# A change to a kernel

A Trainium2 kernel in raw Bass. Each change is traced through the code before it is run; then its result is given, and at the end why.

## The inputs

From the reference program:

~~~python
D_MODEL = 1024
BATCH = 1
SEQ = 1024
DEPTH = 1
DEC_BATCH = 1
DEC_SEQ = 32
PAST_LEN = 2048
CHUNK = 64
N_META = 16
D_LRU = 512
LRU_BLOCKS = 8
LRU_BLOCK = D_LRU // LRU_BLOCKS
CONV_W = 4
LRU_C = 8.0
MLSTM_HEADS = 4
MLSTM_HEAD_DIM = 128
D_MLSTM = MLSTM_HEADS * MLSTM_HEAD_DIM
D_MIX = D_LRU + D_MLSTM
D_IN = 2 * D_LRU + 4 * D_MLSTM + 2 * MLSTM_HEADS
PEER_HEADS = 8
PEER_KEYS = 128
PEER_EXPERTS = PEER_KEYS * PEER_KEYS
PEER_QDIM = 256
PEER_HALF = PEER_QDIM // 2
PEER_TOPK = 16
PEER_BLOCK = 128
EPS = 1e-6
kernel_name = 'hymba_rglru_mlstm_peer_stream_step'
~~~

The reference program's inputs, by name, type and shape:

~~~text
x_prompt: float32 [1, 1024, 1024]
x_sample: float32 [1, 32, 1024]
state_conv: float32 [1, 1, 3, 512]
state_lru: float32 [1, 1, 512]
state_mlstm_c: float32 [1, 1, 4, 128, 128]
state_mlstm_n: float32 [1, 1, 4, 128]
state_mlstm_m: float32 [1, 1, 4]
meta_tokens: float32 [16, 1024]
w_in: float32 [1, 1024, 3080]
b_gates: float32 [1, 8]
conv_w: float32 [1, 4, 512]
conv_b: float32 [1, 512]
lru_wa: float32 [1, 8, 64, 64]
lru_ba: float32 [1, 512]
lru_wx: float32 [1, 8, 64, 64]
lru_bx: float32 [1, 512]
lru_lambda: float32 [1, 512]
mlstm_norm: float32 [1, 512]
w_out: float32 [1, 1024, 1024]
norm_mix: float32 [1, 1024]
norm_ffn: float32 [1, 1024]
peer_wq: float32 [1, 1024, 2048]
peer_keys1: float32 [1, 128, 128]
peer_keys2: float32 [1, 128, 128]
peer_u: float32 [1, 16384, 1024]
peer_v: float32 [1, 16384, 1024]
norm_final: float32 [1024]
~~~

## The kernel

This version passes the check below. Parts that the changes do not touch are left out, as marked.

~~~python
import numpy as np
import concourse.bass as bass
from concourse import mybir
from contextlib import ExitStack
D_MODEL = 1024
SEQ = 1024
SAMPLE = 32
META = 16
D_LRU = 512
HEADS = 4
HEAD = 128
CONV_W = 4
D_IN = 2 * D_LRU + 4 * HEADS * HEAD + 2 * HEADS
PEER_HEADS = 8
TOPK = 16
P = 128
CM = D_MODEL // P
FT = D_LRU // P
BLOCKS = SEQ // P
EPS = 1e-6
GELU_CUBIC = 0.044715
# ... lines 22 to 28 stand in the diff
HEAD_TICKS = TOPK
BLOCK_TICKS = PEER_HEADS * HEAD_TICKS
QUERY_TICKS = 5
T_QUERY = 1
# ... lines 33 to 41 left out
T_CHUNK = 74
T_OUT = 91
T_NORM2 = 105
T_QUERY0 = 110
# ... lines 46 to 48 left out
MIXER_LEAD = 3
def spread(ap, axis, n):
    shape = list(ap.shape)
    shape[axis] = n
    return ap.to_broadcast(shape)
def is_count(v, number):
    return isinstance(v, int) and v == number
def program(nc, x_prompt, x_sample, meta, w_in, vecs, conv_w, b_gates, lru_wa, lru_wx, w_out, ffn_row, final_row,
            wq, keys, peer_u, peer_v, conv0, lru0, c0, m0, y_prompt, y_sample, conv_out, lru_out, c_out, m_out):
    fp32, u32 = mybir.dt.float32, mybir.dt.uint32
    ALU, ACT, AX = mybir.AluOpType, mybir.ActivationFunctionType, mybir.AxisListType
    ctx = ExitStack()
    with ctx:
        def sb(name, shape, dt=fp32):
            return ctx.enter_context(nc.sbuf_tensor(name, shape, dt))
        def sem(name):
            return ctx.enter_context(nc.semaphore(name))
# ... lines 66 to 69 left out
        keysT = sb("keysT", [P, 2, P])
# ... lines 71 to 75 left out
        ident = sb("ident", [P, P])
        mask = sb("mask", [P, P])
        rep = sb("rep", [P, SAMPLE])
# ... lines 79 to 81 left out
        neg = sb("neg", [P, 2 * FT])
        nbf = sb("nbf", [HEADS, 1])
# ... lines 84 to 96 stand in the diff
        xl = sb("xl", [P, FT, CONV_W - 1 + P])
        G = sb("G", [P, FT, P])
# ... lines 99 to 115 left out
        eh = sb("eh", [P, 2, TOPK])
# ... lines 117 to 127 left out
        q2 = G
# ... lines 129 to 135 left out
        choice_s = [ring[:, QUERY_SLOTS, 0:256], ring[:, QUERY_SLOTS, 256:512]]
        rowbuf = {"xl": rows_s[:, 0:512], "k": rows_s[:, 512:1024], "gates": temps_s[:, 768:768 + 2 * HEADS],
                  "gl": ring[:, QUERY_SLOTS, 0:512], "q": ring[:, QUERY_SLOTS, 512:1024]}
        BOTH = SAMPLE + META
# ... lines 140 to 146 stand in the diff
            return b[:, :].rearrange("p (f t) -> p f t", f=FT)
        def pair(b):
            return b[:, 0:2 * (HEAD + 1)].rearrange("p (h e) -> p h e", h=2)
        s_small = sem("s_small")
        s_rows_bc = sem("s_rows_bc")
        s_state_in = sem("s_state_in")
        s_win = [sem(f"s_win{g}") for g in range(7)]
        s_wout = sem("s_wout")
        s_x = sem("s_x")
        s_wq = [sem("s_wq0"), sem("s_wq1")]
        s_wq_s = [sem(f"s_wq_s{r}") for r in range(QUERY_SLOTS)]
        s_row = [sem(f"s_row{r}") for r in range(RING)]
        s_y_out = sem("s_y_out")
        s_state_out = sem("s_state_out")
        s_zero = sem("s_zero")
        s_blocks = sem("s_blocks")
        s_const = sem("s_const")
        s_pool = sem("s_pool")
        s_setup = sem("s_setup")
        s_setup_e, s_setup_l, s_setup_a = sem("s_setup_e"), sem("s_setup_l"), sem("s_setup_a")
# ... lines 167 to 173 stand in the diff
        s_gl_ps, s_gl, s_gl_arg, s_gl_exp = sem("s_gl_ps"), sem("s_gl"), sem("s_gl_arg"), sem("s_gl_exp")
        s_ri_ps, s_ri_exp, s_r, s_a, s_m2, s_mult, s_lru = (sem(f"s_{n}") for n in ("ri_ps", "ri_exp", "r", "a", "m2", "mult", "lru"))
        s_q_ps, s_q, s_k_ps, s_k, s_v_ps, s_v = (sem(f"s_{n}") for n in ("q_ps", "q", "k_ps", "k", "v_ps", "v"))
        s_g_ps, s_fneg, s_fabs, s_fln, s_mrow, s_rows = (sem(f"s_{n}") for n in ("g_ps", "fneg", "fabs", "fln", "mrow", "rows"))
        s_dg, s_cols_ps, s_cols, s_bc_ps, s_qd, s_wmask, s_w = (sem(f"s_{n}") for n in ("dg", "cols_ps", "cols", "bc_ps", "qd", "wmask", "w"))
        s_kt_ps, s_kw, s_s_ps, s_p, s_num_ps, s_num, s_c_ps, s_c = (sem(f"s_{n}") for n in ("kt_ps", "kw", "s_ps", "p", "num_ps", "num", "c_ps", "c"))
        s_o_ps, s_o, s_hsq, s_hrs, s_ym, s_ym_ps, s_ymT = (sem(f"s_{n}") for n in ("o_ps", "o", "hsq", "hrs", "ym", "ym_ps", "ymT"))
        s_out_ps, s_h2, s_rstd2, s_xn2, s_x2_ps, s_x2 = (sem(f"s_{n}") for n in ("out_ps", "h2", "rstd2", "xn2", "x2_ps", "x2"))
        s_qp_ps, s_q2, s_score, s_topk, s_gmax, s_gate, s_sel = (sem(f"s_{n}") for n in ("qp_ps", "q2", "score", "topk", "gmax", "gate", "sel"))
        s_qs_tile, s_qrow, s_qs_ps, s_q2s, s_score_s = (sem(f"s_{n}") for n in ("qs_tile", "qrow", "qs_ps", "q2s", "score_s"))
        s_rows_ps, s_rowbuf = sem("s_rows_ps"), sem("s_rowbuf")
        s_pool_turn, s_dve_turn, s_sp_turn = sem("s_pool_turn"), sem("s_dve_turn"), sem("s_sp_turn")
        s_dve, s_act = sem("s_dve"), sem("s_act")
        def streams_before(b):
            return 0 if b is None else b + 1
        def experts_before(b):
            return 0 if b is None else b * P + SAMPLE
        def heads_before(b):
            return 0 if b is None else b * PEER_HEADS + SAMPLE // TOPK
        def n_experts(b):
            return SAMPLE if b is None else P
# ... lines 195 to 212 stand in the diff
            return 1 if is_count(v, 0) or is_count(v, 1) else v
        def tokens_of(v, n):
            return slice(SAMPLE, SAMPLE + n) if is_count(v, 1) else slice(0, n)
# ... lines 216 to 219 left out
        def _(sp):
            w_cols = w_in.rearrange("(c p) n -> p c n", p=P)
            def load_win(g):
                lo, hi = 512 * g, min(512 * g + 512, D_IN)
                sp.dma_start(win[:, :, lo:hi], w_cols[:, :, lo:hi]).then_inc(s_win[g], 16)
# ... lines 225 to 263 left out
            for half in range(2):
                lo = half * 64
# ... lines 266 to 294 left out
        def _(pool):
            pool.memset(wa[:, :, :], 0.0).then_inc(s_zero, 1)
            pool.memset(wx[:, :, :], 0.0).then_inc(s_zero, 1)
            pool.memset(ident[:, :], 0.0).then_inc(s_pool, 1)
            pool.memset(mask[:, :], 0.0).then_inc(s_pool, 1)
            pool.memset(rep[:, :], 0.0).then_inc(s_pool, 1)
            pool.memset(ones4[:, :], 1.0).then_inc(s_const, 1)
            pool.memset(eps[:, :], EPS).then_inc(s_const, 1)
            pool.memset(vt[:, :, HEAD:HEAD + 1], 1.0).then_inc(s_const, 1)
            pool.iota(iota[:, :], pattern=[[1, TOPK]], base=0, channel_multiplier=0,
                      allow_small_or_imprecise_dtypes=True).then_inc(s_const, 1)
            pool.wait_ge(s_pool, 3)
            pool.affine_select(out=ident[:, :], in_=ident[:, :], compare_op=ALU.not_equal, fill=1.0, base=0,
                               pattern=[[-1, P]], channel_multiplier=1).then_inc(s_const, 1)
            pool.affine_select(out=mask[:, :], in_=mask[:, :], compare_op=ALU.is_ge, fill=MASKED, base=0,
                               pattern=[[1, P]], channel_multiplier=-1).then_inc(s_const, 1)
            for q in range(COPIES):
# ... lines 312 to 323 stand in the diff
                    if b is None and which == U and e == QUERY_SLOTS:
                        pool.wait_ge(s_sel, SAMPLE // TOPK)
# ... lines 326 to 346 stand in the diff
                return nc.tensor.matmul(out, lhsT, rhs, start=start, stop=stop)
            def project(out, lo, width, n):
                for c in range(CM):
                    last = mm(out, win[:, c, lo:lo + width], xT[:, c, 0:n], start=c == 0, stop=c == CM - 1)
# ... lines 351 to 355 left out
            def project_part(v, n, b, lo, part, name):
# ... lines 357 to 360 left out
                if part == FT - 1:
                    pe.wait_ge(s_rowbuf, rows_count(name))
                    mine = tokens_of(v, n)
# ... lines 364 to 376 stand in the diff
                        pe.wait_ge(s_xn, projected(v))
                        m = BOTH if is_count(v, 0) else n
# ... lines 379 to 381 left out
                if tick - T_XL in PARTS:
                    f = PARTS.index(tick - T_XL)
                    if f == 0:
                        pe.wait_ge(s_win[0], 16)
                        pe.wait_ge(s_xt, projected(v))
                        if looped(v):
                            pe.wait_ge(s_topk, 2 + (w - 1) * PEER_HEADS)
                    last = project_part(v, n, bA, 0, f, "xl")
                    if f == FT - 1:
# ... lines 391 to 396 stand in the diff
                        project_rows(bB[0:BOTH, 0:2 * HEADS], D_IN - 2 * HEADS, 2 * HEADS, BOTH)
                if tick == T_GATES + 1:
                    if n == P:
                        last = project(bB[0:HEADS, P:P + n], D_IN - HEADS, HEADS, n)
                    else:
                        pe.wait_ge(s_rowbuf, rows_count("gates"))
                        mine = tokens_of(v, n)
# ... lines 404 to 430 left out
                if tick == T_LRU:
                    if is_count(v, 0):
# ... lines 433 to 438 stand in the diff
                        last = mm(by4(bB)[:, f, 0:n], wx[:, f, :], xc[:, f, 0:n])
                    last.then_inc(s_ri_ps, 1)
                if full and tick - T_V in WIDE_PARTS:
# ... lines 442 to 458 left out
                if tick == T_V + 1:
                    if full:
# ... lines 461 to 466 stand in the diff
                if full and tick - T_O in WIDE_PARTS:
                    part = WIDE_PARTS.index(tick - T_O)
# ... lines 469 to 488 left out
                if full and tick == T_CHUNK + 7:
                    pe.wait_ge(s_qd, w + 1)
                    pe.wait_ge(s_p, w + 1)
                    for f in range(HEADS):
                        out = pair(bank[f // 2])[0:n, f % 2, :]
# ... lines 494 to 500 stand in the diff
                    pe.wait_ge(s_lru, v + 1)
                    if full:
# ... lines 503 to 514 left out
                if tick - T_OUT in OUT_PARTS:
# ... lines 516 to 522 left out
                    for half in range(2):
                        last = mm(bank[half][0:n, :], y, wout[:, c, 512 * half:512 * half + 512], start=c == 0, stop=c == CM - 1)
                    if c == CM - 1:
# ... lines 526 to 531 stand in the diff
            def query(b, head, step):
                half, part = divmod(step, 2)
                if not 0 <= step < 4:
                    return
                ft = 2 * head + half
                if part == 0:
# ... lines 538 to 541 left out
                    pe.wait_ge(s_wq[half], b * 128 + 16 * head + 16)
                    for c in range(CM):
# ... lines 544 to 553 stand in the diff
                    if ft == 0:
                        pe.wait_ge(s_x2, 1)
                    pe.wait_ge(s_wq_s[ft % QUERY_SLOTS], ft // QUERY_SLOTS * 16 + 16)
                    group, at = divmod(ft, 2 * COPIES)
                    q, half = divmod(at, 2)
# ... lines 559 to 574 left out
            def take_up(b):
                n = n_experts(b)
                pe.wait_ge(s_h2, streams_before(b) + 1)
                if b is None:
                    pe.wait_ge(s_topk, 2)
                else:
                    pe.wait_ge(s_acc_out, streams_before(b))
# ... lines 582 to 632 stand in the diff
            def link(ins):
                count[0] += 1
                ins.then_inc(s_act, 1)
                act.wait_ge(s_act, count[0])
# ... lines 637 to 639 left out
            def a(out, in_, func, **kw):
                return nc.scalar.activation(out, in_, func, **kw)
# ... lines 642 to 644 left out
            def rows_out(b, width, name):
                act.wait_ge(s_rows_ps, rows_count(name))
                a(rowbuf[name][0:BOTH, :], b[0:BOTH, 0:width], ACT.Copy).then_inc(s_rowbuf, 1)
            def mixer(v, w, n, full, tick):
# ... lines 649 to 766 left out
            def query(b, head, step):
                half = (step - 1) // 2
# ... lines 769 to 776 left out
            def query_sample(tick):
                for group in range(2):
# ... lines 779 to 781 left out
                    if tick == T_SAMPLE_Q + 8 * group + 10:
                        act.wait_ge(s_qs_ps, group + 1)
                        a(q2_s[:, :, :], acc[:, 512 * group + 256:512 * group + 512].rearrange("p (f t) -> p f t", f=2),
                          ACT.Copy).then_inc(s_q2s, 1)
                    if tick == T_SAMPLE_Q + 8 * group + 15:
                        weigh(PEER_HEADS - 2 + group, group + 1)
            def take_over(b):
# ... lines 789 to 793 left out
                else:
                    act.wait_ge(s_dot, experts_before(b))
                    last = a(xcur[:, :], xn[:, :], ACT.Copy)
                last.then_inc(s_xcur, 1)
# ... lines 798 to 810 stand in the diff
                y = xn[0:n, :]
                link(a(y, acc[0:n, :], ACT.Square, accum_out=stat[0:n, 6:7]))
                a(y, acc[0:n, :], ACT.Copy).then_inc(s_acc_out, 1)
                rstd(n, 6, D_MODEL).then_inc(s_rstd_y, 1)
# ... lines 815 to 825 stand in the diff
            a(sp_t[:, 2, :], sp_t[:, 1, :], ACT.Ln, bias=1.0).then_inc(s_setup_l, 1)
            for tick in range(T_MIXER, BLOCK_TICKS):
                mixer(0, 0, SAMPLE, True, tick)
            take_over(None)
# ... lines 830 to 870 stand in the diff
            count = [0]
            def link(ins):
                count[0] += 1
                ins.then_inc(s_dve, 1)
                dve.wait_ge(s_dve, count[0])
                return ins
# ... lines 877 to 881 left out
            tt, ts, stt = dve.tensor_tensor, dve.tensor_scalar, dve.scalar_tensor_tensor
            def setup():
                dve.wait_ge(s_small, 64)
                link(ts(sp_t[:, 0, :], vec[:, lam], -1.0, None, ALU.mult))
                stt(sp_t[:, 1, :], sp_t[:, 0, :], -1.0, sp_t[:, 0, :], ALU.mult, ALU.max).then_inc(s_setup_a, 1)
# ... lines 887 to 917 left out
            def choose(scores, temps, hh, chosen, step):
                less, sums = temps
                mine = slice(TOPK * hh, TOPK * hh + TOPK)
                if step == 0:
                    top16(scores[0], less[:, 0:P], tops[:, 0, :], topi[:, 0, :])
                if step == 1:
                    top16(scores[1], less[:, P:2 * P], tops[:, 1, :], topi[:, 1, :])
                    tt(sums.rearrange("p (a b) -> p a b", a=TOPK), spread(tops[:, 0, :].unsqueeze(2), 2, TOPK),
                       spread(tops[:, 1, :].unsqueeze(1), 1, TOPK), ALU.add).then_inc(s_topk, 1)
                if step == 2:
                    dve.wait_ge(s_topk, chosen)
# ... lines 929 to 931 left out
                if step == 3:
                    ts(ci[:, 1, :], ci[:, 0, :], 4, None, ALU.logical_shift_right)
                    link(ts(ci[:, 2, :], ci[:, 0, :], TOPK - 1, None, ALU.bitwise_and))
# ... lines 935 to 941 stand in the diff
                    return
                if step == 0:
# ... lines 944 to 955 stand in the diff
                    if 0 <= step < 5:
                        if step == 0:
                            dve.wait_ge(s_score_s, group + 1)
                        pair_of = [acc[:, 512 * group + P * half:512 * group + P * half + P] for half in range(2)]
                        choose(pair_of, choice_s, PEER_HEADS - 2 + group, group + 1, step)
            def mixer(v, w, n, full, tick):
# ... lines 962 to 1042 left out
                if tick == T_V + 7:
                    dve.wait_ge(s_kt_ps, v + 1)
                    dve.wait_ge(s_cols, v + 1)
                    mine = tokens_of(v, n)
# ... lines 1047 to 1052 left out
                if full and tick == T_CHUNK + 5:
                    dve.wait_ge(s_w, w + 1)
                    dve.wait_ge(s_s_ps, w + 1)
                    tt(t3[0:n, :, 0:n], t3[0:n, :, 0:n], by4(bC)[0:n, :, 0:n], ALU.mult).then_inc(s_p, 1)
                if full and tick == T_CHUNK + 9:
# ... lines 1058 to 1064 left out
                    for b in range(2):
                        last = tt(t1[0:n, 2 * b:2 * b + 2, :], pair(bank[b])[0:n, :, 0:HEAD],
                                  spread(den[0:n, 2 * b:2 * b + 2].unsqueeze(2), 2, HEAD), ALU.mult)
                    last.then_inc(s_num, 1)
                if full and tick == T_CHUNK + 10:
# ... lines 1070 to 1076 stand in the diff
                    last.then_inc(s_c, 1)
                if not full:
# ... lines 1079 to 1083 left out
                if tick == T_CHUNK + 14:
                    link(tt(t1[0:n, :, :], t1[0:n, :, :], sigo[0:n, :, :], ALU.mult))
                    dve.wait_ge(s_hrs, w + 1)
                    tt(t1[0:n, :, :], t1[0:n, :, :], spread(hstat[0:n, :].unsqueeze(2), 2, HEAD), ALU.mult).then_inc(s_ym, 1)
# ... lines 1088 to 1098 left out
            def dot(b, e):
                slot, arrived = row_of(0, b, e)
# ... lines 1101 to 1105 left out
            def gelu_arg(b, g):
                first = column(b, TOPK * g)
# ... lines 1108 to 1116 left out
            def coefficients(b, g):
                dve.wait_ge(s_gexp, heads_before(b) + g + 1)
                link(ts(gl_a[:, :], gl_a[:, :], 1.0, None, ALU.add))
                link(dve.reciprocal(gl_a[:, :], gl_a[:, :]))
                tt(coef[:, column(b, TOPK * g):column(b, TOPK * g) + TOPK], gl_a[:, :], gl_b[:, :], ALU.mult).then_inc(s_coef, 1)
            def dots_of(b, e):
                dot(b, e)
                if e % TOPK == TOPK - 1:
                    gelu_arg(b, e // TOPK)
            def finish(b):
                n = n_experts(b)
                dve.wait_ge(s_rstd_y, streams_before(b) + 1)
                y = xn[0:n, :]
                stt(y, y, stat[0:n, 8:9], final_bc[0:n, :], ALU.mult, ALU.mult).then_inc(s_y, 1)
# ... lines 1131 to 1140 stand in the diff
            dve.wait_ge(s_state_out, 64)
            dve.memset(xl[:, :, 0:CONV_W - 1], 0.0)
            dve.memset(hst[:, :], 0.0)
            dve.memset(C[:, :, :], 0.0)
            dve.memset(mst[:, :], 0.0).then_inc(s_reset, 1)
            dve.wait_ge(s_reset, 1)
# ... lines 1147 to 1163 stand in the diff
                beside(0, tick, False)
# ... lines 1165 to 1184 stand in the diff
                beside(b, tick, False)
            coefficients(b, PEER_HEADS - 1)
# ... lines 1187 to 1242 left out
~~~

## The check

Each version is built for the chip and then run in the instruction-level simulator with its race detector on. The run must end, and the outputs must be finite and agree with the reference within bounds. A version can fail by a data race, a semaphore race, a deadlock, NaN or inf, wrong values, a read of memory that it has not written, or a refusal by the build. The simulator fills memory that was never written with NaN and refuses most reads of bytes that still belong to an earlier tile.

## Change 1, to the kernel above

~~~diff
--- before.py
+++ after.py
@@ -22,7 +22,9 @@
 GELU_SCALE = -2.0 * (2.0 / np.pi) ** 0.5
 COPIES = P // SAMPLE
 RING = 8
-DIAGS = 4
+SETS = 8
+LAG = TOPK + 2
+GROUPS = P // SAMPLE
 QUERY_SLOTS = 5
 VECS = 5 * FT + CM
 MASKED = -1.0e30
@@ -84,13 +86,17 @@
         decay_c = sb("decay_c", [P, 2 * FT])
         sp_t = sb("sp_t", [P, 6, FT])
         ring = sb("ring", [P, RING, D_MODEL])
+        xcur = sb("xcur", [P, D_MODEL])
         idx = sb("idx", [P, PEER_HEADS * TOPK], u32)
         gate = sb("gate", [P, PEER_HEADS * TOPK])
         dots = sb("dots", [P, PEER_HEADS * TOPK])
         coef = sb("coef", [P, PEER_HEADS * TOPK])
         gl_a = sb("gl_a", [P, TOPK])
         gl_b = sb("gl_b", [P, TOPK])
-        diag = sb("diag", [P, DIAGS, P])
+        wv = sb("wv", [P, SETS, SAMPLE])
+        idxv = sb("idxv", [P, P], u32)
+        coefv = sb("coefv", [P, P])
+        ef = sb("ef", [P, TOPK])
         h = sb("h", [P, D_MODEL])
         xn = sb("xn", [P, D_MODEL])
         xT = sb("xT", [P, CM, P])
@@ -140,7 +146,6 @@
         def wq_s(ft):
             return ring[:, ft % QUERY_SLOTS, :].rearrange("p (c t) -> p c t", c=CM)
         acc = ctx.enter_context(nc.psum_tensor("acc", [P, D_MODEL], fp32))
-        xcur = ctx.enter_context(nc.psum_tensor("xcur", [P, D_MODEL], fp32))
         bank = [ctx.enter_context(nc.psum_tensor(f"bank{b}", [P, 512], fp32)) for b in range(4)]
         bA, bB, bC, bD = bank
         def by4(b):
@@ -167,7 +172,8 @@
         s_reset = sem("s_reset")
         s_xcur = sem("s_xcur")
         s_dot, s_arg, s_gexp, s_coef = sem("s_dot"), sem("s_arg"), sem("s_gexp"), sem("s_coef")
-        s_diag, s_vsum, s_acc0 = sem("s_diag"), sem("s_vsum"), sem("s_acc0")
+        s_wv, s_vsum, s_acc0 = sem("s_wv"), sem("s_vsum"), sem("s_acc0")
+        s_idx_ps, s_idxv, s_coef_ps, s_coefv = sem("s_idx_ps"), sem("s_idxv"), sem("s_coef_ps"), sem("s_coefv")
         s_acc_out, s_rstd_y, s_y = sem("s_acc_out"), sem("s_rstd_y"), sem("s_y")
         s_xn, s_xt_ps, s_xt = sem("s_xn"), sem("s_xt_ps"), sem("s_xt")
         s_xl_ps, s_xl, s_xc = sem("s_xl_ps"), sem("s_xl"), sem("s_xc")
@@ -195,18 +201,30 @@
         def column(b, e):
             return P - SAMPLE + e if b is None else e
         def row_of(which, b, e):
-            turn, lead = 2 * P // RING, (2 * SAMPLE + TOPK) // RING
+            lead = 2 * SAMPLE + LAG
             if b is None:
-                before, place = 0, 2 * e + TOPK + 1 if which else e if e < TOPK else 2 * e - TOPK
+                turns, place = 0, 2 * e + LAG + 1 if which else e if e < LAG else 2 * e - LAG
             elif which:
-                before, place = lead + b * turn, 2 * e + 1
-                if is_count(b, BLOCKS - 1) and e >= P - TOPK:
-                    place = e + P - TOPK
-            elif e >= TOPK:
-                before, place = lead + b * turn, 2 * e - 2 * TOPK
+                turns, place = b * (2 * P // RING), lead + 2 * e + 1
+                if is_count(b, BLOCKS - 1) and e >= P - LAG:
+                    place = lead + e + P - LAG
+            elif e >= LAG:
+                turns, place = b * (2 * P // RING), lead + 2 * e - 2 * LAG
             else:
-                before, place = lead + (b - 1) * turn, 2 * (P - TOPK) + 2 * e
-            return place % RING, (before + place // RING + 1) * 16
+                turns, place = (b - 1) * (2 * P // RING), lead + 2 * (P - LAG) + 2 * e
+            return place % RING, (turns + place // RING + 1) * 16
+        def group_column(j):
+            head, k, g = j // TOPK, j % TOPK // GROUPS, j % GROUPS
+            return TOPK * head + GROUPS * g + k
+        def spread_bank(tick):
+            return bD if 64 <= tick < 72 else bC if 80 <= tick < 104 else bB
+        def spread_of(b):
+            return b[:, 0:GROUPS * TOPK].rearrange("p (g j) -> p g j", g=GROUPS)
+        def picked_head(tick):
+            head, off = divmod(tick - T_QUERY - 9, QUERY_TICKS)
+            if off == 0 and 0 <= head < PEER_HEADS - 1:
+                return head + 1
+            return None
         def rows_count(name):
             return ("xl", "gates", "gl", "q", "k").index(name) + 1
         def projected(v):
@@ -312,12 +330,13 @@
                 pool.affine_select(out=rep[:, :], in_=rep[:, :], compare_op=ALU.not_equal, fill=1.0,
                                    base=-SAMPLE * q, pattern=[[-1, SAMPLE]], channel_multiplier=1).then_inc(s_pool, 1)
                 pool.wait_ge(s_pool, 4 + q)
-            pool.memset(diag[:, :, :], 0.0).then_inc(s_const, 1)
             U, V = 0, 1
             def gathers(order, held):
                 for place, (which, b, e) in enumerate(order):
                     if which == U and e % TOPK == 0:
                         pool.wait_ge(s_sel, heads_before(b) + e // TOPK + 1)
+                    if which == V and b is not None and e % TOPK == 0:
+                        pool.wait_ge(s_idxv, b * PEER_HEADS + e // TOPK + 1)
                     old = order[place - RING] if place >= RING else held[place] if held else None
                     if old:
                         pool.wait_ge((s_dot, s_vsum)[old[0]], experts_before(old[1]) + old[2] + 1)
@@ -326,21 +345,24 @@
                         pool.wait_ge(s_k_ps, 2)
                     pool.sem_inc(s_pool_turn, 1)
                     slot, _ = row_of(which, b, e)
+                    rows_at = idx[:, column(b, e):column(b, e) + 1]
+                    if which == V and b is not None:
+                        rows_at = idxv[:, group_column(e):group_column(e) + 1]
                     pool.indirect_dma_start(
                         out=ring[:, slot, :], out_offset=None, in_=(peer_u, peer_v)[which],
-                        in_offset=bass.IndirectOffsetOnAxis(ap=idx[:, column(b, e):column(b, e) + 1], axis=0)).then_inc(s_row[slot], 16)
+                        in_offset=bass.IndirectOffsetOnAxis(ap=rows_at, axis=0)).then_inc(s_row[slot], 16)
             def side_by_side(b, ticks):
-                return [x for t in ticks for x in ((U, b, t), (V, b, t - TOPK))]
+                return [x for t in ticks for x in ((U, b, t), (V, b, t - LAG))]
             def over(b):
-                last = (None, SAMPLE - TOPK) if is_count(b, 0) else (b - 1, P - TOPK)
-                return [x for t in range(TOPK) for x in ((U, b, t), (V, last[0], last[1] + t))]
+                last = (None, SAMPLE - LAG) if is_count(b, 0) else (b - 1, P - LAG)
+                return [x for t in range(LAG) for x in ((U, b, t), (V, last[0], last[1] + t))]
             pool.wait_ge(s_qs_tile, 2 * PEER_HEADS)
-            first = [(U, None, t) for t in range(TOPK)] + side_by_side(None, range(TOPK, SAMPLE))
+            first = [(U, None, t) for t in range(LAG)] + side_by_side(None, range(LAG, SAMPLE))
             gathers(first + over(0), None)
             with pool.Fori(0, BLOCKS - 1) as b:
-                gathers(side_by_side(b, range(TOPK, P)) + over(b + 1), over(b)[-RING:])
+                gathers(side_by_side(b, range(LAG, P)) + over(b + 1), over(b)[-RING:])
             b = BLOCKS - 1
-            gathers(side_by_side(b, range(TOPK, P)) + [(V, b, j) for j in range(P - TOPK, P)], over(b)[-RING:])
+            gathers(side_by_side(b, range(LAG, P)) + [(V, b, j) for j in range(P - LAG, P)], over(b)[-RING:])
         @block.tensor
         def _(pe):
             def mm(out, lhsT, rhs, start=True, stop=True):
@@ -364,13 +386,13 @@
                     for f in range(FT):
                         last = nc.tensor.transpose(by4(b)[:, f, 0:n], rowbuf[name][mine, P * f:P * f + P], ident[mine, mine])
                     return last
-            def mixer(v, w, n, full, tick):
+            def mixer(v, w, n, full, tick, b=None):
                 if tick == T_XT:
                     if not is_count(v, 0):
                         pe.wait_ge(s_c, v)
                         pe.wait_ge(s_lru, v)
                     else:
-                        pe.wait_ge(s_const, 7)
+                        pe.wait_ge(s_const, 6)
                     if looped(v):
                         pe.wait_ge(s_q2, (w - 1) * 16)
                     if full:
@@ -391,6 +413,9 @@
                         last.then_inc(s_xl_ps, 1)
                 if tick == T_GATES:
                     pe.wait_ge(s_win[6], 16)
+                    if b is not None:
+                        pe.wait_ge(s_idxv, b * PEER_HEADS + PEER_HEADS)
+                        pe.wait_ge(s_coefv, b * PEER_HEADS + 2)
                     if n == P:
                         project(bB[0:HEADS, 0:n], D_IN - 2 * HEADS, HEADS, n)
                     elif full:
@@ -433,6 +458,8 @@
                         pe.wait_ge(s_blocks, 64)
                     pe.wait_ge(s_xc, v + 1)
                     pe.wait_ge(s_mrow, v + 1)
+                    if b is not None:
+                        pe.wait_ge(s_coefv, b * PEER_HEADS + 3)
                     for f in range(FT):
                         mm(by4(bA)[:, f, 0:n], wa[:, f, :], xc[:, f, 0:n])
                     for f in range(FT):
@@ -461,6 +488,8 @@
                         pe.wait_ge(s_q, w + 1)
                     pe.wait_ge(s_rows, v + 1)
                     pe.wait_ge(s_dg, v + 1)
+                    if b is not None:
+                        pe.wait_ge(s_coefv, b * PEER_HEADS + 4)
                     for a, r in enumerate((3, 1, 2)):
                         mm(bD[tokens_of(v, n), HEADS * a:HEADS * a + HEADS], rows[r][:, 0:n], ident[0:HEADS, 0:HEADS])
                     mm(bD[:, 16:20], ones4[:, :], dg4[:, :]).then_inc(s_cols_ps, 1)
@@ -494,7 +523,9 @@
                         mm(out, t3[0:n, f, 0:n], vt[0:n, f, :], stop=False)
                         last = mm(out, t2[:, f, 0:n], C[:, f, :], start=False)
                     last.then_inc(s_num_ps, 1)
-                if tick == T_CHUNK + 8:
+                if tick == T_CHUNK + 10:
+                    if b is not None:
+                        pe.wait_ge(s_coefv, b * PEER_HEADS + 5)
                     pe.wait_ge(s_kw, v + 1)
                     pe.wait_ge(s_cols, v + 1)
                     pe.wait_ge(s_v, projected(v))
@@ -526,6 +557,8 @@
                         last.then_inc(s_out_ps, 1)
                 if tick == T_NORM2 + 3:
                     pe.wait_ge(s_xn2, w + 1)
+                    if b is not None:
+                        pe.wait_ge(s_coefv, b * PEER_HEADS + 6)
                     for c in range(CM):
                         last = nc.tensor.transpose(by4(bank[2 + c // 4])[:, c % 4, 0:n], xn[0:n, c * P:(c + 1) * P], ident[0:n, 0:n])
                     last.then_inc(s_x2_ps, 1)
@@ -544,10 +577,10 @@
                         last = mm(bank[2 + half][:, 0:P], wq_buf[half][:, c, :], xT[:, c, :], start=c == 0, stop=c == CM - 1)
                     last.then_inc(s_qp_ps, 1)
                 else:
-                    if half == 0 and head >= 2:
-                        pe.wait_ge(s_topk, heads_before(b) + head - 1)
+                    if half == 0 and head >= 1:
+                        pe.wait_ge(s_topk, heads_before(b) + head)
                     pe.wait_ge(s_q2, b * 16 + ft + 1)
-                    mm(bank[head % 2][:, P * half:P * half + P], q2[:, half, :], keysT[:, half, :]).then_inc(s_score, 1)
+                    mm(bA[:, P * half:P * half + P], q2[:, half, :], keysT[:, half, :]).then_inc(s_score, 1)
             def query_sample(tick):
                 ft = tick - T_SAMPLE_Q
                 if 0 <= ft < 2 * PEER_HEADS:
@@ -582,51 +615,100 @@
                 for half in range(2):
                     last = mm(acc[0:n, 512 * half:512 * half + 512], ident[0:n, 0:n], h[0:n, 512 * half:512 * half + 512], stop=False)
                 last.then_inc(s_acc0, 1)
+            def spread_rows(out, values, done):
+                for g in range(GROUPS):
+                    takes = spread(ident[:, SAMPLE * g:SAMPLE * g + SAMPLE].unsqueeze(1), 1, COPIES)
+                    last = mm(spread_of(out)[:, g, :], takes, values)
+                last.then_inc(done, 1)
+            def spread_choice(b, head, tick):
+                pe.wait_ge(s_sel, heads_before(b) + head + 1)
+                if head == 0:
+                    if not is_count(b, 0):
+                        pe.wait_ge(s_coefv, (b - 1) * PEER_HEADS + PEER_HEADS - 1)
+                elif tick > TOPK or not is_count(b, 0):
+                    pe.wait_ge(s_coefv, b * PEER_HEADS + (tick - 1) // TOPK)
+                spread_rows(bB, ef[:, :], s_idx_ps)
+            def spread_coef(b, g, tick, more):
+                pe.wait_ge(s_coef, heads_before(b) + g + 1)
+                if spread_bank(tick) is bB:
+                    seen = PEER_HEADS
+                    if g == 0:
+                        seen = 3
+                    if g == 1:
+                        seen = 6
+                    if g == PEER_HEADS - 1 and not is_count(b, BLOCKS - 1):
+                        seen = PEER_HEADS + 1
+                    pe.wait_ge(s_idxv, b * PEER_HEADS + seen)
+                if more:
+                    if tick == 3 * TOPK + 1:
+                        pe.wait_ge(s_mrow, b + 4)
+                    if tick == 4 * TOPK + 1:
+                        pe.wait_ge(s_q, b + 3)
+                    if tick == 5 * TOPK + 1:
+                        pe.wait_ge(s_p, b + 3)
+                if g or not is_count(b, 0):
+                    pe.wait_ge(s_coefv, b * PEER_HEADS + g)
+                spread_rows(spread_bank(tick), coef[:, TOPK * g:TOPK * g + TOPK], s_coef_ps)
             def expert_sum(b, j):
                 n = n_experts(b)
                 slot, arrived = row_of(1, b, j)
                 pe.wait_ge(s_row[slot], arrived)
-                pe.wait_ge(s_diag, experts_before(b) + j + 1)
+                pe.wait_ge(s_wv, experts_before(b) + j + 1)
+                lo = 0 if b is None else SAMPLE * (j % GROUPS)
+                final = j == n - 1 if b is None else j >= n - GROUPS
                 for half in range(2):
-                    last = mm(acc[0:n, 512 * half:512 * half + 512], diag[:, j % DIAGS, 0:n],
-                              ring[:, slot, 512 * half:512 * half + 512], start=False, stop=j == n - 1)
+                    last = mm(acc[lo:lo + SAMPLE, 512 * half:512 * half + 512], wv[:, j % SETS, :],
+                              ring[:, slot, 512 * half:512 * half + 512], start=False, stop=final)
                 last.then_inc(s_vsum, 1)
             def beside(b, tick, more):
                 for head in range(1, PEER_HEADS):
                     query(b, head, tick - T_QUERY - QUERY_TICKS * (head - 1))
+                head = picked_head(tick)
+                if head is not None:
+                    spread_choice(b, head, tick)
+                if tick % TOPK == 1 and tick > TOPK:
+                    spread_coef(b, tick // TOPK - 1, tick, more)
                 if more:
-                    mixer(b + 3, b + 2, P, True, tick)
+                    mixer(b + 3, b + 2, P, True, tick, b)
                     query(b + 1, 0, tick - T_QUERY0)
+                    if tick == T_QUERY0 + 9:
+                        spread_choice(b + 1, 0, tick)
             for tick in range(T_MIXER, BLOCK_TICKS):
                 mixer(0, 0, SAMPLE, True, tick)
             for tick in range(T_MIXER, BLOCK_TICKS):
                 mixer(1, 1, META, False, tick)
                 query_sample(tick)
             take_up(None)
-            for step in range(TOPK + MIXER_LEAD):
-                if step >= MIXER_LEAD:
+            for step in range(LAG + MIXER_LEAD):
+                if MIXER_LEAD <= step < SAMPLE - LAG + MIXER_LEAD:
                     expert_sum(None, step - MIXER_LEAD)
                 for t in range(T_MIXER + MIXER_PACE * step, T_MIXER + MIXER_PACE * (step + 1)):
                     mixer(2, 1, P, True, t)
                     query(0, 0, t - T_QUERY0)
-            for tick in range(TOPK):
-                expert_sum(None, SAMPLE - TOPK + tick)
+                    if t == T_QUERY0 + 9:
+                        spread_choice(0, 0, t)
+            for tick in range(LAG):
+                expert_sum(None, SAMPLE - LAG + tick)
                 beside(0, tick, False)
             take_up(0)
             with pe.Fori(0, BLOCKS - 1) as b:
-                for tick in range(TOPK, BLOCK_TICKS):
-                    expert_sum(b, tick - TOPK)
+                for tick in range(LAG, BLOCK_TICKS):
+                    expert_sum(b, tick - LAG)
                     beside(b, tick, True)
-                for tick in range(TOPK):
-                    expert_sum(b, P - TOPK + tick)
+                for tick in range(LAG):
+                    expert_sum(b, P - LAG + tick)
+                    if tick == 1:
+                        spread_coef(b, PEER_HEADS - 1, tick, False)
                     beside(b + 1, tick, False)
                 take_up(b + 1)
             b = BLOCKS - 1
-            for tick in range(TOPK, BLOCK_TICKS):
-                expert_sum(b, tick - TOPK)
+            for tick in range(LAG, BLOCK_TICKS):
+                expert_sum(b, tick - LAG)
                 beside(b, tick, False)
-            for j in range(P - TOPK, P):
-                expert_sum(b, j)
+            for tick in range(LAG):
+                if tick == 1:
+                    spread_coef(b, PEER_HEADS - 1, tick, False)
+                expert_sum(b, P - LAG + tick)
         @block.scalar
         def _(act):
             count = [0]
@@ -798,13 +880,26 @@
             def gelu_exp(b, g):
                 act.wait_ge(s_arg, heads_before(b) + g + 1)
                 a(gl_a[:, :], gl_a[:, :], ACT.Exp, scale=GELU_SCALE).then_inc(s_gexp, 1)
-            def diagonal(b, j):
-                if j % TOPK == 0:
-                    act.wait_ge(s_coef, heads_before(b) + j // TOPK + 1)
-                if b is not None or j >= DIAGS:
-                    act.wait_ge(s_vsum, experts_before(b) + j - DIAGS + 1)
-                a(diag[:, j % DIAGS, 0:n_experts(b)], rep[:, :] if b is None else ident[:, :], ACT.Copy,
-                  scale=coef[:, column(b, j):column(b, j) + 1]).then_inc(s_diag, 1)
+            def spread_coef(b, g, tick):
+                act.wait_ge(s_coef_ps, b * PEER_HEADS + g + 1)
+                act.wait_ge(s_wv, experts_before(b))
+                for q in range(COPIES):
+                    mine = slice(SAMPLE * q, SAMPLE * q + SAMPLE)
+                    last = a(coefv[mine, TOPK * g:TOPK * g + TOPK].rearrange("p (g k) -> p g k", g=GROUPS),
+                             spread_of(spread_bank(tick))[mine, :, GROUPS * q:GROUPS * q + GROUPS], ACT.Copy)
+                last.then_inc(s_coefv, 1)
+            def weights(b, j):
+                if b is None:
+                    if j % TOPK == 0:
+                        act.wait_ge(s_coef, heads_before(b) + j // TOPK + 1)
+                    at = coef[:, column(b, j):column(b, j) + 1]
+                else:
+                    if j % TOPK == 0:
+                        act.wait_ge(s_coefv, b * PEER_HEADS + j // TOPK + 1)
+                    at = coefv[:, group_column(j):group_column(j) + 1]
+                if b is not None or j >= SETS:
+                    act.wait_ge(s_vsum, experts_before(b) + j - SETS + 1)
+                a(wv[:, j % SETS, :], rep[:, :], ACT.Copy, scale=at).then_inc(s_wv, 1)
             def finish(b):
                 n = n_experts(b)
                 act.wait_ge(s_vsum, experts_before(b) + n)
@@ -815,11 +910,13 @@
             def beside(b, tick, more):
                 for head in range(1, PEER_HEADS):
                     query(b, head, tick - T_QUERY - QUERY_TICKS * (head - 1))
+                if tick % TOPK == 1 and tick > TOPK:
+                    spread_coef(b, tick // TOPK - 1, tick)
                 if more:
                     mixer(b + 3, b + 2, P, True, tick)
                     query(b + 1, 0, tick - T_QUERY0)
             nc.scalar.preload_act_table_set("natural_log_exp_and_others")
-            act.wait_ge(s_const, 7)
+            act.wait_ge(s_const, 6)
             act.wait_ge(s_setup_a, 1)
             a(sp_t[:, 1, :], sp_t[:, 1, :], ACT.Exp, scale=-1.0).then_inc(s_setup_e, 1)
             act.wait_ge(s_setup_e, 1)
@@ -830,41 +927,53 @@
             for tick in range(T_MIXER, BLOCK_TICKS):
                 mixer(1, 1, META, False, tick)
                 query_sample(tick)
-            for step in range(TOPK + MIXER_LEAD):
+            for step in range(LAG + MIXER_LEAD):
                 if step == MIXER_LEAD:
                     gelu_exp(None, 0)
-                if step >= MIXER_LEAD:
-                    diagonal(None, step - MIXER_LEAD)
+                if MIXER_LEAD <= step < SAMPLE - LAG + MIXER_LEAD:
+                    weights(None, step - MIXER_LEAD)
                 for t in range(T_MIXER + MIXER_PACE * step, T_MIXER + MIXER_PACE * (step + 1)):
                     mixer(2, 1, P, True, t)
                     query(0, 0, t - T_QUERY0)
             take_over(0)
             gelu_exp(None, 1)
-            for tick in range(TOPK):
-                diagonal(None, SAMPLE - TOPK + tick)
+            for tick in range(LAG):
+                weights(None, SAMPLE - LAG + tick)
+                if tick == TOPK:
+                    gelu_exp(0, 0)
                 beside(0, tick, False)
             finish(None)
             with act.Fori(0, BLOCKS - 1) as b:
                 restart()
-                for tick in range(TOPK, BLOCK_TICKS):
+                for tick in range(LAG, BLOCK_TICKS):
                     if tick % TOPK == 0:
                         gelu_exp(b, tick // TOPK - 1)
-                    diagonal(b, tick - TOPK)
+                    weights(b, tick - LAG)
                     beside(b, tick, True)
                 take_over(b + 1)
-                gelu_exp(b, PEER_HEADS - 1)
-                for tick in range(TOPK):
-                    diagonal(b, P - TOPK + tick)
+                for tick in range(LAG):
+                    if tick == 0:
+                        gelu_exp(b, PEER_HEADS - 1)
+                    if tick == 1:
+                        spread_coef(b, PEER_HEADS - 1, tick)
+                    if tick == TOPK:
+                        gelu_exp(b + 1, 0)
+                    weights(b, P - LAG + tick)
                     beside(b + 1, tick, False)
                 finish(b)
             restart()
             b = BLOCKS - 1
-            for tick in range(TOPK, BLOCK_TICKS + TOPK):
+            for tick in range(LAG, BLOCK_TICKS):
                 if tick % TOPK == 0:
                     gelu_exp(b, tick // TOPK - 1)
-                diagonal(b, tick - TOPK)
-                if tick < BLOCK_TICKS:
-                    beside(b, tick, False)
+                weights(b, tick - LAG)
+                beside(b, tick, False)
+            for tick in range(LAG):
+                if tick == 0:
+                    gelu_exp(b, PEER_HEADS - 1)
+                if tick == 1:
+                    spread_coef(b, PEER_HEADS - 1, tick)
+                weights(b, P - LAG + tick)
             finish(b)
         @block.vector
         def _(dve):
@@ -935,7 +1044,8 @@
                     pick(0, temps)
                 if step == 4:
                     pick(1, temps)
-                    stt(idx[:, mine], eh[:, 0, :], float(P), eh[:, 1, :], ALU.mult, ALU.add).then_inc(s_sel, 1)
+                    link(stt(ef[:, :], eh[:, 0, :], float(P), eh[:, 1, :], ALU.mult, ALU.add))
+                    dve.tensor_copy(idx[:, mine], ef[:, :]).then_inc(s_sel, 1)
             def query(b, head, step, tick):
                 step -= 4
                 if not 0 <= step < 5:
@@ -944,12 +1054,19 @@
                     dve.wait_ge(s_score, b * 16 + 2 * head + 2)
                     held()
                 if step == 4:
-                    if tick >= TOPK and head > 0:
+                    if tick >= LAG and head > 0:
                         dve.wait_ge(s_acc0, streams_before(b) + 1)
                     elif not is_count(b, 0):
                         dve.wait_ge(s_vsum, experts_before(b - 1) + TOPK * head + TOPK)
-                pair_of = [bank[head % 2][:, P * half:P * half + P] for half in range(2)]
+                pair_of = [bA[:, P * half:P * half + P] for half in range(2)]
                 choose(pair_of, choice, head, heads_before(b) + head + 1, step)
+            def spread_choice(b, head):
+                dve.wait_ge(s_idx_ps, b * PEER_HEADS + head + 1)
+                for q in range(COPIES):
+                    mine = slice(SAMPLE * q, SAMPLE * q + SAMPLE)
+                    last = dve.tensor_copy(idxv[mine, TOPK * head:TOPK * head + TOPK].rearrange("p (g k) -> p g k", g=GROUPS),
+                                           spread_of(bB)[mine, :, GROUPS * q:GROUPS * q + GROUPS])
+                last.then_inc(s_idxv, 1)
             def query_sample(tick):
                 for group in range(2):
                     step = tick - (T_SAMPLE_Q + 8 * group + 12)
@@ -1070,7 +1187,7 @@
                     dve.wait_ge(s_num, w + 1)
                     link(tt(t4[0:n, :, :], t1[0:n, :, :], t1[0:n, :, :], ALU.mult))
                     dve.tensor_reduce(hstat[0:n, :], t4[0:n, :, :], AX.X, ALU.add).then_inc(s_hsq, 1)
-                if tick == T_CHUNK + 11:
+                if tick == T_CHUNK + 12:
                     dve.wait_ge(s_c_ps, v + 1)
                     for f in range(HEADS):
                         last = stt(C[:, f, :], C[:, f, :], cols[:, 4, f:f + 1], pair(bank[2 + f // 2])[:, f % 2, :], ALU.mult, ALU.add)
@@ -1131,10 +1248,15 @@
             def beside(b, tick, more):
                 for head in range(1, PEER_HEADS):
                     query(b, head, tick - T_QUERY - QUERY_TICKS * (head - 1), tick)
+                head = picked_head(tick)
+                if head is not None:
+                    spread_choice(b, head)
                 if more:
                     mixer(b + 3, b + 2, P, True, tick)
                     query(b + 1, 0, tick - T_QUERY0, tick)
-            dve.wait_ge(s_const, 7)
+                    if tick == T_QUERY0 + 9:
+                        spread_choice(b + 1, 0)
+            dve.wait_ge(s_const, 6)
             setup()
             for tick in range(T_MIXER, BLOCK_TICKS):
                 mixer(0, 0, SAMPLE, True, tick)
@@ -1147,17 +1269,21 @@
             for tick in range(T_MIXER, BLOCK_TICKS):
                 mixer(1, 1, META, False, tick)
                 query_sample(tick)
-            for e in range(TOPK):
+            for e in range(LAG):
                 dots_of(None, e)
-            for step in range(TOPK + MIXER_LEAD):
+            for step in range(LAG + MIXER_LEAD):
                 if step == MIXER_LEAD:
                     coefficients(None, 0)
-                if step >= MIXER_LEAD:
-                    dots_of(None, TOPK + step - MIXER_LEAD)
+                if MIXER_LEAD <= step < SAMPLE - LAG + MIXER_LEAD:
+                    dots_of(None, LAG + step - MIXER_LEAD)
                 for t in range(T_MIXER + MIXER_PACE * step, T_MIXER + MIXER_PACE * (step + 1)):
                     mixer(2, 1, P, True, t)
                     query(0, 0, t - T_QUERY0, t)
-            for tick in range(TOPK):
+                    if t == T_QUERY0 + 9:
+                        spread_choice(0, 0)
+            for tick in range(LAG):
+                if tick == TOPK:
+                    coefficients(0, 0)
                 dots_of(0, tick)
                 if tick == 0:
                     coefficients(None, 1)
@@ -1165,20 +1291,22 @@
             finish(None)
             with dve.Fori(0, BLOCKS - 1) as b:
                 restart()
-                for tick in range(TOPK, BLOCK_TICKS):
+                for tick in range(LAG, BLOCK_TICKS):
                     if tick % TOPK == 0:
                         coefficients(b, tick // TOPK - 1)
                     dots_of(b, tick)
                     beside(b, tick, True)
-                for tick in range(TOPK):
+                for tick in range(LAG):
                     if tick == 0:
                         coefficients(b, PEER_HEADS - 1)
+                    if tick == TOPK:
+                        coefficients(b + 1, 0)
                     dots_of(b + 1, tick)
                     beside(b + 1, tick, False)
                 finish(b)
             restart()
             b = BLOCKS - 1
-            for tick in range(TOPK, BLOCK_TICKS):
+            for tick in range(LAG, BLOCK_TICKS):
                 if tick % TOPK == 0:
                     coefficients(b, tick // TOPK - 1)
                 dots_of(b, tick)
~~~

### Trace

**Step 1. The hunks in order.**
- Constants: `DIAGS` goes; `SETS = 8`, `LAG = 18`, `GROUPS = 4` come in.
- SBUF: `xcur` moves in from PSUM; `wv`, `idxv`, `coefv`, `ef` are added, `diag` goes.
- Semaphores: `s_diag` becomes `s_wv`; `s_idx_ps`, `s_idxv`, `s_coef_ps`, `s_coefv` are new.
- Helpers: `row_of` is rewritten with `LAG`; `group_column`, `spread_bank`, `spread_of`, `picked_head` are added.
- Pool: the `diag` memset goes; V gathers of a block use `idxv`; orders use `LAG`.
- PE: waits on `s_coefv`/`s_idxv` in the mixer; state product at `T_CHUNK + 10`; scores only in `bA`; `spread_choice`, `spread_coef`, 32-partition `expert_sum`; new loops.
- ACT: `spread_coef`, `weights`; new loops.
- DVE: `ef`, `spread_choice`; C update at `T_CHUNK + 12`; new loops.

**Step 2. Space.** SBUF per partition gains 4096 (`xcur`) + 1024 (`wv`) + 512 + 512 + 64 and loses 2048, net 4160 bytes. The total cannot be formed from the printed lines. PSUM falls to `acc` (2 banks) plus four banks.

**Step 3. Does `s_const` still reach 6, and is `rep` finished before ACT reads it?** Increments: `ones4`, `eps`, `vt`, `iota`, `ident`, `mask`: six. `rep` was formerly covered by the `diag` memset behind `pool.wait_ge(s_pool, 4 + q)`. Now `weights(None, 0)` waits `s_coef`, which needs dots, which need `s_row` from gathers that Pool issues after `s_pool` reached 7. The chain closes it.

**Step 4. Ring places.** `lead = 82`. Sample: U 0..17 at 0..17, U(18) at 18, V(0) at 19, U(31) at 44, V(13) at 45. U(0,0): turns -32, place 302, that is 46; V(None,14) = 47. V(None,31) = 81, U(0,18) = 82, V(0,0) = 83. Middle: U(0,127) = 300, V(0,109) = 301, U(1,0) = 302, V(0,110) = 303. Last block: V(110) = 82 + 110 + 110 = 302 after 301. The body has 256 items, or 32 turns. The places agree with issue order.

**Step 5. The regrouping.** The stationary operand is `ident[:, 32g:32g+32]` repeated four times, so `bank[p, g, j]` holds token 32g + p % 32, choice j. Partition group q keeps choices 4q..4q+3 at columns 4g + k. `group_column(j)` gives 16·head + 4g + k with g = j % 4, k = j % 16 // 4, and `lo = 32 * (j % 4)` matches. Every choice is summed once. `final` is true for the last four j, one per quadrant. `take_up` starts the accumulation before them. `ef` is at most 16383, exact in fp32.

**Step 6. Is `ef` rewritten before PE has read it?** DVE writes it at tick 9 + 5(head-1), waits `s_idx_ps` at the next tick, and writes again four ticks later. Head 0 is written at 118 and waited at 119. That wait closes it.

**Step 7. `idxv` overwritten under V gathers.** Heads 0, 1, 2 of the next block wait `s_vsum` for `TOPK * head + TOPK` of the old one. Head 3 is chosen at tick 19, past `LAG`, and waits `s_acc0`, incremented after the old block's last sum. Each sum waits on its `s_row`. Closed.

**Step 8. Scores in one bank.** PE waits `s_topk >= heads_before(b) + head` before head's first half. That is the previous head's step 1, after both `top16` reads. `T_XL` waits `2 + (b + 1) * 8`, which covers head 7. Closed.

**Step 9. `bB` between the two spreads.** Choices run at ticks 10, 15, ... 40 and 119; coefficients at 17, 33, 49, 113 and 1. At 17 `seen = 3` (heads 0..2), at 33 `seen = 6`, at 49 and 113 it is 8, at tick 1 it is 9, or 8 for the last block. In the other direction, tick 20 waits `s_coefv` 8b + 1, tick 35 waits 8b + 2, tick 119 waits 8b + 7. These counts agree.

**Step 10. The mixer's banks.** Tick 49 waits `s_mrow` b + 4, and `T_LRU` waits 8b + 3. Tick 65 waits `s_q` b + 3, and the `bD` columns wait 8b + 4. Tick 81 waits `s_p` b + 3, and the state product at 84 waits 8b + 5. Tick 97 in `bC` has no direct wait on `s_c`; DVE's `s_ym` at tick 88 follows the C update at 86, but the PE wait on it lies in left-out lines, so this stays unproved. `T_NORM2 + 3` waits 8b + 6.

**Step 11. Do PE and ACT issue sums, weights and spreads in compatible orders?** In the body ticks PE does `expert_sum(b, tick - LAG)` and then `beside`, which holds `spread_coef`. ACT does `weights(b, tick - LAG)` and then `beside`. These match.
The tail of the loop body is different, at tick 1 with j = 110 + 1 = 111. PE:
`expert_sum(b, P - LAG + tick)`
`if tick == 1: spread_coef(b, PEER_HEADS - 1, tick, False)`
ACT:
`if tick == 1: spread_coef(b, PEER_HEADS - 1, tick)`
and only afterwards `weights(b, P - LAG + tick)`.

**Step 12. Values at b = 0.** Before tick 1 ACT has issued weights 0..110, so `s_wv` reaches 32 + 111 = 143. PE's `expert_sum(0, 111)` waits `s_wv >= 32 + 111 + 1 = 144`. Only `weights(0, 111)` can supply it.
ACT stands ahead of that at `act.wait_ge(s_coef_ps, 0 + 7 + 1)`, value 8. Seven spreads (g = 0 at tick 17, then 33, 49, 65, 81, 97, 113) have given 7. The eighth comes from PE's `spread_rows` behind `expert_sum(0, 111)`.
Could another engine raise either semaphore? `s_wv` is raised only in `weights`, `s_coef_ps` only in PE's `spread_coef`. Could a queue pass its wait? The Trainium skill (PSUM page) has ScalarE as strict FIFO and PE matmuls in program order. Neither gets past. The cycle is closed.

**Step 13. The last block as a contrast.** There PE calls `spread_coef` before `expert_sum(b, P - LAG + tick)` and ACT calls `spread_coef` before `weights`. That pair is consistent, but it is never reached.

**Step 14. Does the run get as far as the cycle?** In the prologue the sample sums 0..13 pair with weights 0..13 at steps 3..16, then 14..31 over 18 ticks. `spread_coef(0, 0)` at tick 17 needs `coefficients(0, 0)` and `gelu_exp(0, 0)`, both at tick 16. ACT's wait `s_wv >= 32` follows `weights(None, 31)`. No earlier block appears in the printed lines.

**Step 15. Weighing.** The PE/ACT cycle at tail tick 1 of the first loop trip holds on every schedule. The unproved `bC` access at tick 97 is only a possibility. The forecast is a deadlock.

Verdict before the run: it deadlocks (chance of passing: 3 in 100).

### Result

The version was refused by the build.

~~~text
AssertionError: matmul: the stationary operand (lhsT) lowers to [[128, 128], [0, 4], [1, 32]], which must be a [K, M] pattern with exactly one free dimension (got 3 dims including the partition dim); slice or rearrange lhsT so its free dims merge (the compiler back end: "RHS AP can only have one free dimension")
  line 689, in _: spread_choice(0, 0, t)
  line 630, in spread_choice: spread_rows(bB, ef[:, :], s_idx_ps)
  line 621, in spread_rows: last = mm(spread_of(out)[:, g, :], takes, values)
  line 369, in mm: return nc.tensor.matmul(out, lhsT, rhs, start=start, stop=stop)
~~~

## Trying a fix

The message says that the stationary operand lowers to `[[128, 128], [0, 4], [1, 32]]`. That is `takes` in `spread_rows`: 32 columns of `ident`, repeated by a zero step over `COPIES`. Steps 0 and 1 cannot merge into one free dimension, and step 5 passed over this. A repair has to put token 32g + p % 32 on all four partition quadrants with plain operands. A matmul per quadrant q, with `ident[:, 32g:32g+32]` stationary and output partitions from 32q, does so without more SBUF. A stored repeated selector would need 2048 bytes per partition beside an unprinted total. Both spreads call `spread_rows`, so one edit serves both. The refusal hid the cycle of steps 11 and 12; moving PE's tail `spread_coef` before `expert_sum` matches ACT's order.

~~~diff
--- before.py
+++ after.py
@@ -618,6 +618,7 @@
             def spread_rows(out, values, done):
                 for g in range(GROUPS):
-                    takes = spread(ident[:, SAMPLE * g:SAMPLE * g + SAMPLE].unsqueeze(1), 1, COPIES)
-                    last = mm(spread_of(out)[:, g, :], takes, values)
+                    for q in range(COPIES):
+                        mine = slice(SAMPLE * q, SAMPLE * q + SAMPLE)
+                        last = mm(spread_of(out)[mine, g, :], ident[:, SAMPLE * g:SAMPLE * g + SAMPLE], values)
                 last.then_inc(done, 1)
             def spread_choice(b, head, tick):
@@ -697,7 +698,7 @@
                     beside(b, tick, True)
                 for tick in range(LAG):
-                    expert_sum(b, P - LAG + tick)
                     if tick == 1:
                         spread_coef(b, PEER_HEADS - 1, tick, False)
+                    expert_sum(b, P - LAG + tick)
                     beside(b + 1, tick, False)
                 take_up(b + 1)
~~~

Each stationary operand is now a [128, 32] slice with one free dimension, and each output lies in one quadrant. The last of the 16 matmuls carries the single increment, so counts stay; matmuls complete in program order. At tail tick 1 the spread needs only `s_coef`, `s_idxv` 8b + 9 and `s_coefv` 8b + 7, all supplied earlier. The remaining risks are the SBUF total and a race on a shared bank behind left-out lines. Chance of passing: 66 in 100.

The patched version passed the check.

The run confirms that both edits together build and pass; it was not run on a chip. The patch cures the refusal and keeps the regrouping. In each spread it gives up four matmuls with 128 stationary columns for 16 with 32. Sum 111 now stands behind the last coefficient spread on PE. Neither hunk was tested alone, so the cycle of steps 11 and 12 was never shown by a run. Every spread passes through `spread_rows`, so no second call needed mending.

## Why change 1 failed

The deciding rule, one free dimension for the stationary operand, comes from the message. Two free dimensions of more than one element each merge only where the outer step equals the inner step times the inner count, here 32. The stationary operands printed before the change, such as `diag[:, j % DIAGS, 0:n]` and `wa[:, f, :]`, each have one free dimension, and that protected them.

The trace in hindsight. Step 5 went wrong. It checked the values of the product and assumed that the PE accepts a repeated view as the stationary operand. No step tested the operand's legality.

Steps 11 and 12 describe a separate cycle. Recounted, ACT has issued 32 + 111 = 143 weights when it waits for `s_coef_ps` 8, while `expert_sum(0, 111)` waits for `s_wv` 144. The arithmetic stands, but no run showed the cycle, because the failing version was never built. The patched version does not have it: in the loop's tail PE now issues `spread_coef` before `expert_sum(b, P - LAG + tick)`, which is ACT's order. Step 15 ranked this cycle first although a refusal by the build comes before any run. Step 14 found no earlier block, yet the call at `T_QUERY0 + 9` in the prologue already stops the build.

To carry over. When a change feeds a matmul a new stationary view, whether sliced, rearranged or broadcast, write out its step and count pairs and check that the free dimensions merge into one.
